# A change to a kernel

A Trainium2 kernel in Tile. Each change is traced through the code before it is run; then its result is given, and at the end why.

## The inputs

From the reference program:

~~~python
D_MODEL = 1024
BATCH = 1
SEQ = 256
DEPTH = 2
GRID_W = 64
CTX_LEN = 256
N_Q_HEADS = 8
N_KV_HEADS = 2
GQA_GROUP = N_Q_HEADS // N_KV_HEADS
HEAD_DIM = 64
WINDOW = 128
ATT_BLOCK = 128
ROPE_BASE = 10000.0
Q_DIM = N_Q_HEADS * HEAD_DIM
KV_DIM = N_KV_HEADS * HEAD_DIM
SG_GROUPS = 8
SG_HEAD = 64
SG_WIDTH = SG_GROUPS * SG_HEAD
SG_CHUNK = 128
EVEN_IN = Q_DIM + 2 * KV_DIM + 2 * SG_WIDTH
EVEN_MIX = Q_DIM + SG_WIDTH
CONV_WIDTH = D_MODEL
CONV_K = 3
N_GROUPS = 4
EXPERTS_PER_GROUP = 8
N_EXPERTS = N_GROUPS * EXPERTS_PER_GROUP
TOP_K_IN_GROUP = 2
EXPERT_HIDDEN = D_MODEL // 2
MOE_BLOCK = 128
N_EVEN = (DEPTH + 1) // 2
N_ODD = DEPTH // 2
EPS = 1e-6
NEG_INF = -1e30
FNET_GROUPS = 4
FNET_GROUP_DIM = 128
FNET_WIDTH = FNET_GROUPS * FNET_GROUP_DIM
NA_HEADS = 8
NA_HEAD_DIM = 64
NA_WIDTH = NA_HEADS * NA_HEAD_DIM
NA_KH = 8
NA_KW = 16
NA_SCALE = NA_HEAD_DIM ** -0.5
MLA_HEADS = 8
MLA_Q_LORA = 256
MLA_KV_LORA = 128
MLA_NOPE_DIM = 64
MLA_ROPE_DIM = 32
MLA_V_DIM = 64
def setup_inputs(seed=0):
    out = dict(first_inputs(seed))
    for name, value in second_inputs(seed + 1).items():
        if name != "x":
            out[name + "_2"] = value
    return out
def setup_inputs(seed=0):
    import zlib
    import numpy as np
    out = dict(_drawn_inputs(seed))
    spreads = {}
    factors = {'attn_sink': 8.0,
     'b_router_group': 8.0,
     'b_router_expert': 6.199,
     'c_ctx_2': 3.522,
     'ln_in_g_2': 2.775,
     'b_mod_2': 3.321,
     'mla_q_norm_g_2': 8.0,
     'mla_kv_norm_g_2': 8.0,
     'w_qr_2': 5.008,
     'na_rpb_2': 8.0}
    for name, (base, spread) in spreads.items():
        noise = np.random.default_rng([zlib.crc32(name.encode()), seed]).standard_normal(out[name].shape)
        drawn = base * np.exp(spread * noise) if base else spread * noise
        out[name] = jnp.asarray(drawn.astype(out[name].dtype))
    for name, factor in factors.items():
        out[name] = (out[name] * factor).astype(out[name].dtype)
    return out
~~~

## The kernel

This version passes the check below. Parts that the changes do not touch are left out, as marked.

~~~python
from contextlib import ExitStack
import numpy as np
import concourse.bass as bass
from concourse import mybir
from concourse.bass import ds
F32 = mybir.dt.float32
F32R = mybir.dt.float32r
I32 = mybir.dt.int32
U32 = mybir.dt.uint32
AF = mybir.ActivationFunctionType
OP = mybir.AluOpType
AX = mybir.AxisListType
PSUM = bass.MemoryType.PSUM
P, T, D, KJ, TOK = 128, 2, 1024, 8, 256
NEG = -1e30
CAP = 64
COLS = {}
def _cols_layout():
    off = 0
    items = [("c", 8), ("c_ctx", 8), ("c_2", 8), ("c_ctx_2", 8)]
    for l in range(2):
        items += [(f"b_ada{l}", 48), (f"g_norm1_{l}", 8), (f"g_norm2_{l}", 8), (f"b_mod{l}", 48),
                  (f"ln1_g{l}", 8), (f"ln1_b{l}", 8), (f"ln2_g{l}", 8), (f"ln2_b{l}", 8),
                  (f"g_q{l}", 2), (f"g_kv{l}", 1)]
    items += [("g_final", 8), ("ln_in_g", 8), ("ln_in_b", 8), ("conv", 24)]
    for n, w in items:
        COLS[n] = (off, w)
        off += w
    return off
NCOLS = _cols_layout()
def pack_cols(I):
    out = np.zeros((P, NCOLS), np.float32)
    def put(name, a):
        o, w = COLS[name]
        out[:, o:o + w] = a
    def pj(v):
        return np.asarray(v).reshape(P, -1)
    def cp(v):
        return np.asarray(v).reshape(-1, P).T
# ... lines 40 to 59 left out
def constants():
    C = {}
    C["ident"] = np.eye(P, dtype=np.float32)
    C["tri"] = np.triu(np.ones((P, P), np.float32), 1)
    rows = np.repeat(np.arange(4, dtype=np.float32), 64)
    cols = np.tile(np.arange(64, dtype=np.float32), 4)
    inv = (np.float32(10000.0) ** (-np.arange(16, dtype=np.float32) / np.float32(16))).astype(np.float32)
    ar, ac = rows[:, None] * inv, cols[:, None] * inv
    cos = np.concatenate([np.cos(ar), np.cos(ar), np.cos(ac), np.cos(ac)], -1)
    s = np.stack([np.sin(ar), np.sin(ac)], 1)
    sin = np.stack([-s, s], 1)
    rope = np.concatenate([cos, sin.reshape(TOK, 64)], -1).astype(np.float32)
    C["rope1"] = rope.reshape(T, P, 128).transpose(1, 0, 2).copy()
    q = np.arange(TOK)
    m = np.where(np.abs(q[None, :] - q[:, None]) <= 128, 0.0, NEG).astype(np.float32)
    C["mask1"] = m.reshape(T, P, TOK).transpose(1, 0, 2).copy()
    n = np.arange(TOK)
    a = 2 * np.pi * (np.outer(n, n) % TOK) / TOK
    cs = np.concatenate([np.cos(a), np.sin(a)], -1).astype(np.float32)
    C["dft_n"] = cs.reshape(T, P, 512).transpose(1, 0, 2).copy()
    d = np.arange(P)
    a = 2 * np.pi * (np.outer(d, d) % P) / P
    w = (TOK * P) ** -0.5
    C["dft_d"] = np.stack([np.cos(a) * w, -np.sin(a) * w], 1).astype(np.float32)
    inv = (np.float32(10000.0) ** (-np.arange(8, dtype=np.float32) / np.float32(8))).astype(np.float32)
    a = np.concatenate([rows[:, None] * inv, cols[:, None] * inv], -1)
    r2 = np.concatenate([np.cos(a), np.cos(a), -np.sin(a), np.sin(a)], -1).astype(np.float32)
    C["rope2"] = r2.reshape(T, P, 64).transpose(1, 0, 2).copy()
    iota = np.zeros((P, 256 + 40), np.float32)
    iota[:, :256] = np.arange(1, 257)
    iota[:, 256:288] = np.arange(32)
    iota[:, 288:296] = np.arange(8)
    C["iota"] = iota
    return C
BIG = ["x", "ctx", "w_ada", "w_in_even", "w_out_even", "w_in_odd", "w_out_odd", "w_gate", "w_up", "w_down"]
BIG2 = ["ctx_2", "w_mod_2", "w_in_2", "w_uq_2", "w_qr_2", "w_uk_2", "w_uv_2", "w_branch_2", "w_out_2",
        "w_ffn_gate_2", "w_ffn_up_2", "w_ffn_down_2"]
def rpb_layout(rpb):
    q = np.arange(TOK)
    r, c = q // 64, q % 64
    start = np.clip(c - 8, 0, 48)
    dr = r[None, :] - r[:, None] + 7
    dc = c[None, :] - c[:, None] + 15
    inside = (c[None, :] >= start[:, None]) & (c[None, :] < start[:, None] + 16)
    b = rpb[:, :, dr, np.where(inside, dc, 0)]
    b = np.where(inside, b, np.float32(NEG)).astype(np.float32)
    return np.ascontiguousarray(b.reshape(2, 8, T, P, TOK).transpose(0, 1, 3, 2, 4))
def host_arrays(I):
    H = {}
    for n in BIG:
        H[n] = np.ascontiguousarray(I[n])
    H["cols"] = pack_cols(I)
    H["w_r"] = np.ascontiguousarray(np.concatenate(
        [np.asarray(I["w_router_group"]), np.asarray(I["w_router_expert"])], -1))
# ... lines 114 to 127 left out
LIVE = {}
class Queue:
    def __init__(self, net, eng):
        self.net, self.eng = net, eng
    def __getattr__(self, name):
        f = getattr(self.eng, name)
        def call(*a, **k):
            r = f(*a, **k)
            self.net.used(r, [*a, *k.values()])
            return r
        return call
class Engines:
    def __init__(self, net, nc):
        for n in ("tensor", "vector", "scalar", "gpsimd", "sync"):
            setattr(self, n, Queue(net, getattr(nc, n)))
class Net:
    CLASSES = {"w": (8192, 6), "b8": (8192, 6), "b4": (4096, 10), "b2": (2048, 9), "b1": (1024, 8),
               "hi": (2048, 4), "lo": (2048, 4), "krT": (1024, 2), "sm": (256, 32)}
    BANKS = {"mm": 3, "sc": 2, "tr": 2, "po": 1}
    def __init__(self, tc, A, es):
        self.tc, self.A = tc, A
        self.nc = Engines(self, tc.nc)
        self.sb = es.enter_context(tc.tile_pool(name="sb", bufs=1))
        self.ps = es.enter_context(tc.tile_pool(name="ps", bufs=1, space=PSUM))
        self.dram = es.enter_context(tc.tile_pool(name="dram", bufs=1, space=bass.MemoryType.DRAM))
        self.fresh, self.first = {}, {}
        self.n = 0
        self.flip = 0
    def used(self, r, aps):
        self.step = getattr(self, "step", 0) + 1
        for ap in aps:
            name = getattr(getattr(ap, "tensor", None), "name", None)
            if name in LIVE:
                LIVE[name][1:] = [LIVE[name][1] or self.step, self.step]
            tag = self.fresh.pop(name, None)
            if tag is None:
                continue
            prev = self.first.get(tag)
            if prev is not None and prev != r.ins.name:
                self.tc.add_manual_dep(r.ins, prev, mybir.DependencyInfo(mybir.DependencyClass.NoSync,
                                                                        mybir.DependencyReason.SCHED_ONLY),
                                       reason="tiles of a tag in program order")
            self.first[tag] = r.ins.name
    def t(self, tag, shape, dt=F32, name=None):
        self.n += 1
        size, bufs = self.CLASSES[tag]
        assert int(np.prod(shape[1:])) * 4 <= size, (tag, shape)
        x = self.sb.tile(list(shape), dt, name=f"{name or tag}_{self.n}", tag=tag, bufs=bufs)
        self.fresh[x.tensor.name] = tag
        LIVE[x.tensor.name] = [tag, 0, 0]
        return x
    def keep(self, shape, name, dt=F32):
        return self.sb.tile(shape, dt, name=name, tag=name, bufs=1)
    def bank(self, tag="mm", shape=(P, 512), dt=F32):
        self.n += 1
        x = self.ps.tile(list(shape), dt, name=f"{tag}_{self.n}", tag=tag, bufs=self.BANKS[tag])
        self.fresh[x.tensor.name] = tag
        LIVE[x.tensor.name] = [tag, 0, 0]
        return x
    def w(self, shape):
        return self.t("w", shape)
    def b8(self, shape, dt=F32, name=None):
        return self.t("b8", shape, dt, name)
    def b4(self, shape, dt=F32, name=None):
        return self.t("b4", shape, dt, name)
    def b2(self, shape, dt=F32, name=None):
        return self.t("b2", shape, dt, name)
    def small(self, n, dt=F32, name=None):
        return self.t("sm", [P, n], dt, name)
    def evac(self, out, in_):
        self.flip ^= 1
        if self.flip:
            self.nc.scalar.activation(out, in_, AF.Copy)
        else:
            self.nc.vector.tensor_copy(out, in_)
    def evac_affine(self, out, in_, scale, bias):
        self.flip ^= 1
        if self.flip:
            self.nc.scalar.activation(out, in_, AF.Identity, bias=bias, scale=scale)
        else:
            self.nc.vector.tensor_scalar(out, in_, scale, bias, op0=OP.mult, op1=OP.add)
    def rsqrt(self, v, n):
        nc = self.nc
        i = self.small(n, I32)
        y, w, t = self.small(n), self.small(n), self.small(n)
        nc.vector.tensor_scalar(i, v.bitcast(I32), 1, -1, op0=OP.logical_shift_right, op1=OP.bitwise_xor)
        nc.vector.tensor_tensor(y.bitcast(I32), i, self.magic[:, :n], OP.add)
        nc.vector.tensor_scalar(w, v, -0.5, None, op0=OP.mult)
        for _ in range(3):
            nc.vector.tensor_tensor(t, y, y, OP.mult)
            nc.vector.tensor_tensor(t, t, w, OP.mult)
            nc.vector.scalar_tensor_tensor(y, t, 1.5, y, op0=OP.add, op1=OP.mult)
        return y
    def col(self, name):
        o, w = COLS[name]
        return self.cols[:, o:o + w]
    def load_consts(self):
        nc, A = self.nc, self.A
        self.cols = self.keep([P, NCOLS], "cols")
        nc.sync.dma_start(self.cols, A["cols"])
        self.ident = self.keep([P, P], "ident")
        nc.scalar.dma_start(self.ident, A["k_ident"])
        self.magic = self.keep([P, 4], "magic", I32)
        nc.gpsimd.memset(self.magic, 0x5f3759df + 1)
    def load_consts_late(self):
        nc, A = self.nc, self.A
        self.tri = self.keep([P, P], "tri")
        nc.scalar.dma_start(self.tri, A["k_tri"])
        self.ones = self.keep([P, P], "ones")
        nc.gpsimd.memset(self.ones, 1.0)
        self.iota = self.keep([P, 296], "iota")
        nc.scalar.dma_start(self.iota, A["k_iota"])
        self.rope1 = self.keep([P, T, 128], "rope1")
        nc.scalar.dma_start(self.rope1, A["k_rope1"])
        self.mask1 = self.keep([P, T, TOK], "mask1")
        nc.scalar.dma_start(self.mask1, A["k_mask1"])
        self.wr = self.keep([P, 2, 8, 36], "wr")
        for l in range(2):
            nc.scalar.dma_start(self.wr[:, l], A["w_r"][l].rearrange("(p j) n -> p j n", j=8))
        self.br = self.keep([P, 2, 36], "br")
        nc.scalar.dma_start(self.br, A["b_r"][None].to_broadcast([P, 2, 36]))
        self.sink = self.keep([P, 8], "sink")
        nc.scalar.dma_start(self.sink, A["sink"].to_broadcast([P, 8]))
        self.gsgu = self.keep([P, 512], "gsgu")
        nc.scalar.dma_start(self.gsgu, A["g_sgu"].to_broadcast([P, 512]))
    def silu_cols(self):
        nc = self.nc
        o = COLS["c"][0]
        c4 = self.cols[:, o:o + 32]
        t = self.small(32)
        nc.scalar.activation(t, c4, AF.Tanh, scale=0.5)
        s = self.small(32)
        nc.vector.scalar_tensor_tensor(s, t, 1.0, c4, op0=OP.add, op1=OP.mult)
        self.sT = []
        for b in range(2):
            st = self.keep([P, 8, 32], f"sT{b}")
            nc.vector.memset(st, 0.0)
            for i in range(2):
                nc.vector.tensor_scalar(st[:, :, i], s[:, 16 * b + 8 * i:16 * b + 8 * i + 8], 0.5, None, op0=OP.mult)
            self.sT.append(st)
    def mods(self, w, bias, b, name, groups=(0, 1, 2)):
        nc = self.nc
        mc = self.keep([P, 2, 6, 8], name)
        wv = w.rearrange("(p j) n -> p j n", j=8)
        for g in groups:
            ps = self.bank()
            for k in range(8):
                wt = self.w([P, 2, P, 2, 4])
                nc.sync.dma_start(wt.rearrange("p a b c d -> p (a b c d)"), wv[:, k, 2048 * g:2048 * g + 2048])
                for q in range(4):
                    nc.tensor.matmul(ps[32 * q:32 * q + 32, :], self.sT[b][:, k, :], wt[:, q // 2, :, q % 2, :],
                                     start=(k == 0), stop=(k == 7))
            m = self.b2([P, P, 4])
            nc.scalar.activation(m.rearrange("p a b -> p (a b)"), ps, AF.Copy)
            pt = self.bank("tr", (P, 4, 4, 32))
            for r in range(4):
                nc.tensor.transpose(pt[:, r].rearrange("p a b -> p (a b)"), m[:, :, r], self.ident)
            for s in range(2):
                nc.vector.tensor_tensor(
# ... lines 287 to 290 left out
    def bcast(self, col, add=None):
        nc = self.nc
        g = self.b4([P, P, 8], name="bc")
        for h in range(2):
            pt = self.bank("tr", (P, 4, P))
            for r in range(4):
                j = 4 * h + r
                nc.tensor.transpose(pt[:, r], col[:, j:j + 1].to_broadcast([P, P]), self.ident)
            if add is None:
                self.evac(g[:, :, 4 * h:4 * h + 4], pt.rearrange("p r q -> p q r"))
            else:
                nc.vector.tensor_scalar(g[:, :, 4 * h:4 * h + 4], pt.rearrange("p r q -> p q r"), add, None, op0=OP.add)
        return g.rearrange("p a b -> p (a b)")
    def rms(self, x, n, eps):
        nc = self.nc
        ss = self.small(T)
        for t in range(T):
            junk = self.b4([P, n], name="junk")
            nc.scalar.activation(junk, x[:, t], AF.Square, scale=float(n) ** -0.5, accum_out=ss[:, t:t + 1])
        v = self.small(T)
        nc.vector.tensor_scalar(v, ss, eps, None, op0=OP.add)
        return self.rsqrt(v, T)
    def normed(self, x, rstd, out):
        for t in range(T):
            self.nc.vector.tensor_scalar(out[:, t], x[:, t], rstd[:, t:t + 1], None, op0=OP.mult)
    def to_T(self, x, out, scale=None, bias=None):
        nc = self.nc
        xv = x.rearrange("p t (q j) -> p t j q", j=8)
        for jj in range(4):
# ... lines 320 to 325 left out
            else:
                for a in range(2):
                    j = 2 * jj + a
                    self.evac_affine(out[:, j, :], pt[:, a, :], scale[:, j:j + 1], bias[:, j:j + 1])
    def scale_col(self, sc, g):
        o = self.small(8)
        self.nc.vector.scalar_tensor_tensor(o, sc, 1.0, g, op0=OP.add, op1=OP.mult)
        return o
    def load_w(self, w, c0, n, order="pj", K=1024, r3=False, q=None):
        nc = self.nc
        kj = K // P
# ... lines 337 to 339 left out
        for k0 in range(0, kj, step):
# ... lines 341 to 351 left out
    def split(self, x):
        hi, lo = self.t("hi", x.shape, F32R), self.t("lo", x.shape, F32R)
        self.nc.scalar.activation(hi, x, AF.Copy)
        self.nc.vector.tensor_tensor(lo, x, hi.bitcast(F32), OP.subtract)
        return hi, lo
    @staticmethod
    def passes(l, r):
        if len(l) == 1:
            return [(l[0], r[0])]
        return [(l[0], r[0]), (l[0], r[1]), (l[1], r[0])]
    def accumulate(self, out, terms):
        mm = [p for l, r in terms for p in self.passes(l, r)]
        for i, (l, r) in enumerate(mm):
            self.nc.tensor.matmul(out, l, r, start=(i == 0), stop=(i == len(mm) - 1))
    def dense_tok(self, hT, t, W, n):
        ps = self.bank()
        self.accumulate(ps[:, :n], [(tuple(h[:, k, P * t:P * t + P] for h in hT), w) for k, w in enumerate(W)])
        return ps
    def dense_ch(self, hT, W, m0):
        ps = self.bank()
        self.accumulate(ps[:, :TOK], [(tuple(x[:, m0:m0 + P] for x in w), tuple(h[:, k, :] for h in hT))
                                      for k, w in enumerate(W)])
        return ps
    def interleaved(self, groups):
        last = len(groups[0][1]) - 1
        for k in range(last + 1):
            for out, terms in groups:
                mm = self.passes(*terms[k])
                for i, (l, r) in enumerate(mm):
                    self.nc.tensor.matmul(out, l, r, start=(k == 0 and i == 0), stop=(k == last and i == len(mm) - 1))
    def all_tok(self, hT, w, c0, n, r3, done, order="pj", K=1024):
        step = 256 if r3 else 512
        for c in range(0, n, step):
            m = min(step, n - c)
            W = self.load_w(w, c0 + c, m, order, K, r3)
            pss = [self.bank()[:, :m] for _ in range(T)]
            self.interleaved([(pss[t], [(tuple(h[:, k, P * t:P * t + P] for h in hT), x) for k, x in enumerate(W)])
                              for t in range(T)])
            for t in range(T):
                done(t, c, m, pss[t])
    def all_ch(self, hT, w, c0, n, r3, done, order="pj", K=1024):
        step = 256 if r3 else 512
        for c in range(0, n, step):
            W = self.load_w(w, c0 + c, step, order, K, r3)
            for m in range(0, step, 256):
                pss = [self.bank()[:, :TOK] for _ in range(2)]
                self.interleaved([(pss[i], [(tuple(x[:, m + P * i:m + P * i + P] for x in W[k]),
                                             tuple(h[:, k, :] for h in hT)) for k in range(len(W))])
                                  for i in range(2)])
                for i in range(2):
                    done((c + m) // P + i, pss[i])
    def attend(self, H, nk, score, V, yT, add=None, sink=None, scale=1.0):
        nc = self.nc
        NKC = nk // P
# ... lines 406 to 457 left out
        nc, A = self.nc, self.A
# ... lines 459 to 471 left out
        hT, hcT = self.b8([P, 8, TOK], name="hT"), self.b8([P, 8, TOK], name="hcT")
# ... lines 473 to 483 left out
        hT = self.b8([P, 8, TOK], name="hT")
# ... lines 485 to 491 left out
    def residual(self, lat, yT, W, gate):
        nc = self.nc
        for t in range(T):
            for h in range(2):
                ps = self.dense_tok((yT,), t, W[h], 512)
                m = self.b2([P, 512], name="mix")
                s = slice(512 * h, 512 * h + 512)
                nc.vector.tensor_tensor(m, ps, gate[:, s], OP.mult)
                nc.gpsimd.tensor_tensor(lat[:, t, s], lat[:, t, s], m, OP.add)
    def rope_first(self, out, src, t, ng, nh):
        nc = self.nc
        n = ng * nh * 64
# ... lines 504 to 514 left out
        nc.vector.tensor_tensor(ov, ov, tmp.rearrange("p (g c d) -> p g c d", g=ng, d=64), OP.add)
    def even_mixer(self, hT, hcT, attT):
        nc, A = self.nc, self.A
        w = A["w_in_even"][0]
# ... lines 519 to 533 left out
        for i, src in enumerate((hcT, hT)):
# ... lines 535 to 544 left out
        pt = self.bank("tr", (P, 4, P))
# ... lines 546 to 549 left out
        def score(ps, h, t):
            g, c = divmod(h, 4)
            nc.tensor.matmul(ps, qT[64 * g:64 * g + 64, c, P * t:P * t + P], kTf[64 * g:64 * g + 64, :],
                             start=True, stop=True)
# ... lines 554 to 563 left out
        mv = self.small(2 * T)
# ... lines 565 to 570 left out
        for t in range(T):
            nc.vector.tensor_scalar(z[:, t], z[:, t], mv[:, 2 * t:2 * t + 1], rs[:, t:t + 1],
                                    op0=OP.subtract, op1=OP.mult)
            nc.vector.tensor_tensor(z[:, t], z[:, t], self.gsgu, OP.mult)
        wsp = self.b4([P, 8, P], name="wsp")
        nc.scalar.dma_start(wsp, A["w_spT"])
        bsp = self.b2([P, 4, P], name="bsp")
        nc.scalar.dma_start(bsp, A["b_spb"])
        for c in range(4):
            pu = self.dense_ch((hT,), Wu, P * c)
            u = self.b2([P, T, P], name="u")
            nc.scalar.activation(u.rearrange("p t i -> p (t i)"), pu[:, :TOK], AF.Gelu)
            pg = self.bank("mm", (P, T, P))
            for t in range(T):
                for a in range(2):
                    h = 2 * c + a
                    nc.tensor.matmul(pg[64 * a:64 * a + 64, t], z[:, t, 64 * h:64 * h + 64], wsp[:, h, :],
                                     start=True, stop=True)
            sg = self.b2([P, T, P], name="sg")
            nc.vector.tensor_tensor(sg, pg, bsp[:, c][:, None].to_broadcast([P, T, P]), OP.add)
            nc.vector.tensor_tensor(attT[:, 4 + c, :], sg.rearrange("p t i -> p (t i)"),
                                    u.rearrange("p t i -> p (t i)"), OP.mult)
    def conv_mixer(self, hT, oc):
        nc, A = self.nc, self.A
        w = A["w_in_odd"][0]
        cw = self.col("conv").rearrange("p (k j) -> p k j", k=3)
        for half in range(2):
# ... lines 598 to 600 left out
            for cc in range(4):
                j = 4 * half + cc
                px = self.dense_ch((hT,), Wx, P * cc)
                xt = self.b2([P, TOK], name="xt")
                nc.scalar.activation(xt, px[:, :TOK], AF.Copy)
                pc = self.dense_ch((hT,), Wc, P * cc)
                y = self.b2([P, TOK + 2], name="y")
                nc.gpsimd.memset(y[:, 0:1], 0.0)
                nc.gpsimd.memset(y[:, TOK + 1:TOK + 2], 0.0)
                nc.vector.tensor_tensor(y[:, 1:TOK + 1], pc[:, :TOK], xt, OP.mult)
                cv = self.b2([P, TOK], name="cv")
                nc.vector.tensor_scalar(cv, y[:, 0:TOK], cw[:, 0, j:j + 1], None, op0=OP.mult)
                for k in (1, 2):
                    nc.vector.scalar_tensor_tensor(cv, y[:, k:k + TOK], cw[:, k, j:j + 1], cv, op0=OP.mult, op1=OP.add)
                pb = self.dense_ch((hT,), Wb, P * cc)
                nc.vector.tensor_tensor(oc[:, j, :], pb[:, :TOK], cv, OP.mult)
    def moe(self, l, lat, mc):
        nc, A = self.nc, self.A
        r = self.rms(lat, D, 1e-6)
        xh = self.b8([P, T, D], name="xh")
        self.normed(lat, r, xh)
        h2T = self.b8([P, 8, TOK], name="h2T")
        scale, shift = self.scale_col(mc[:, 0, 4], self.col(f"g_norm2_{l}")), mc[:, 0, 3]
        self.to_T(xh, h2T, scale, shift)
        At = self.small(T * 32, name="At")
        Wt = self.small(T * 32, name="Wt")
        for t in range(T):
            ps = self.bank("tr", (P, 512))
            for k in range(8):
                nc.tensor.matmul(ps[:, :36], h2T[:, k, P * t:P * t + P], self.wr[:, l, k, :],
                                 start=(k == 0), stop=(k == 7))
            lg = self.small(40, name="lg")
            nc.vector.memset(lg[:, 4:8], NEG)
            nc.vector.tensor_tensor(lg[:, 0:4], ps[:, 0:4], self.br[:, l, 0:4], OP.add)
            nc.vector.tensor_tensor(lg[:, 8:40], ps[:, 4:36], self.br[:, l, 4:36], OP.add)
            mx, mi = self.small(8, name="mx"), self.small(8, U32, name="mi")
            nc.vector.max(mx, lg[:, 0:8])
            nc.vector.max_index(mi, mx, lg[:, 0:8])
            q = self.small(16, name="q")
            nc.vector.tensor_scalar(q[:, 0:1], mx[:, 0:1], -1.0, None, op0=OP.mult)
            ex = self.small(4, name="ex")
            nc.scalar.activation(ex, lg[:, 0:4], AF.Exp, bias=q[:, 0:1], accum_out=q[:, 1:2])
            nc.vector.reciprocal(q[:, 2:3], q[:, 1:2])
            nc.vector.tensor_copy(q[:, 3:4], mi[:, 0:1])
            oh = self.small(4, name="oh")
            nc.vector.tensor_scalar(oh, self.iota[:, 256:260], q[:, 3:4], None, op0=OP.is_equal)
            es = self.small(8, name="es")
            nc.vector.tensor_scalar(es, lg[:, 8:16], oh[:, 0:1], None, op0=OP.mult)
            for g in range(1, 4):
                nc.vector.scalar_tensor_tensor(es, lg[:, 8 + 8 * g:16 + 8 * g], oh[:, g:g + 1], es,
                                               op0=OP.mult, op1=OP.add)
            mx2, mi2 = self.small(8, name="mx2"), self.small(8, U32, name="mi2")
            nc.vector.max(mx2, es)
            nc.vector.max_index(mi2, mx2, es)
            nc.vector.tensor_copy(q[:, 4:6], mi2[:, 0:2])
            nc.vector.tensor_scalar(q[:, 6:7], q[:, 3:4], 8.0, None, op0=OP.mult)
            nc.vector.tensor_scalar(q[:, 4:6], q[:, 4:6], q[:, 6:7], None, op0=OP.add)
            nc.vector.tensor_scalar(q[:, 7:8], mx2[:, 0:1], -1.0, None, op0=OP.mult)
            nc.scalar.activation(q[:, 9:10], mx2[:, 1:2], AF.Exp, bias=q[:, 7:8])
            nc.vector.tensor_scalar(q[:, 10:11], q[:, 9:10], 1.0, None, op0=OP.add)
            nc.vector.reciprocal(q[:, 11:12], q[:, 10:11])
            nc.vector.tensor_tensor(q[:, 12:13], q[:, 11:12], q[:, 2:3], OP.mult)
            nc.vector.tensor_tensor(q[:, 13:14], q[:, 12:13], q[:, 9:10], OP.mult)
            a, w = At[:, 32 * t:32 * t + 32], Wt[:, 32 * t:32 * t + 32]
            e32 = self.iota[:, 256:288]
            nc.vector.tensor_scalar(a, e32, q[:, 4:5], None, op0=OP.is_equal)
            nc.vector.scalar_tensor_tensor(a, e32, q[:, 5:6], a, op0=OP.is_equal, op1=OP.add)
            nc.vector.tensor_scalar(w, e32, q[:, 4:5], q[:, 12:13], op0=OP.is_equal, op1=OP.mult)
            w2 = self.small(32, name="w2")
            nc.vector.tensor_scalar(w2, e32, q[:, 5:6], q[:, 13:14], op0=OP.is_equal, op1=OP.mult)
            nc.vector.tensor_tensor(w, w, w2, OP.add)
        pp = self.bank("tr", (P, 512))
        nc.tensor.matmul(pp[:, 0:32], self.tri, At[:, 0:32], start=True, stop=True)
        nc.tensor.matmul(pp[:, 32:64], self.ones, At[:, 0:32], start=True, stop=False)
        nc.tensor.matmul(pp[:, 32:64], self.tri, At[:, 32:64], start=False, stop=True)
        pos = self.small(T * 32, name="pos")
        nc.vector.scalar_tensor_tensor(pos, pp[:, 0:64], 1.0, At, op0=OP.add, op1=OP.mult)
        xhi, xlo = self.b8([P, T, D], F32R, name="xhi"), self.b8([P, T, D], F32R, name="xlo")
        for t in range(T):
            nc.scalar.activation(xhi[:, t], xh[:, t], AF.Copy)
            nc.vector.tensor_tensor(xlo[:, t], xh[:, t], xhi[:, t].bitcast(F32), OP.subtract)
        acc = self.b8([P, T, D], name="acc")
        for g in range(8):
            dd = self.b2([P, T, 4, CAP], F32R, name="dd")
            dw = self.b2([P, T, 4, CAP], name="dw")
            for t in range(T):
                pv = pos[:, 32 * t + 4 * g:32 * t + 4 * g + 4][:, :, None].to_broadcast([P, 4, CAP])
                wv = Wt[:, 32 * t + 4 * g:32 * t + 4 * g + 4][:, :, None].to_broadcast([P, 4, CAP])
                nc.vector.tensor_tensor(dd[:, t], self.iota[:, :CAP][:, None, :].to_broadcast([P, 4, CAP]), pv,
                                        OP.is_equal)
                nc.vector.tensor_tensor(dw[:, t], dd[:, t].bitcast(F32), wv, OP.mult)
            xg = self.b8([P, 8, 4 * CAP], name="xg")
            for jj in range(4):
                ps = self.bank("mm", (P, 2, 4 * CAP))
                for a in range(2):
                    j = 2 * jj + a
                    n = 0
                    for t in range(T):
                        for src in (xhi, xlo):
                            nc.tensor.matmul(ps[:, a], src[:, t].rearrange("p (q j) -> p j q", j=8)[:, j],
                                             dd[:, t].rearrange("p e s -> p (e s)"), start=(n == 0), stop=(n == 3))
                            n += 1
                    self.evac_affine(xg[:, j, :], ps[:, a], scale[:, j:j + 1], shift[:, j:j + 1])
            ys = []
            for pr in range(2):
                e0 = 4 * g + 2 * pr
                wg, wu, wd = {}, {}, {}
                for m, dst in ((A["w_gate"], wg), (A["w_up"], wu)):
                    for k0 in range(0, 8, 4):
                        for e in range(2):
                            wt = self.w([P, 4, 512])
                            nc.sync.dma_start(wt, m[l, e0 + e].rearrange("(p j) n -> p j n", j=8)[:, k0:k0 + 4])
                            for i in range(4):
                                dst[e, k0 + i] = wt[:, i]
                for c0 in range(0, 4, 2):
                    for e in range(2):
                        wt = self.w([P, 2, 1024])
                        nc.sync.dma_start(wt, A["w_down"][l, e0 + e].rearrange("(p c) n -> p c n", c=4)[:, c0:c0 + 2])
                        for i in range(2):
                            wd[e, c0 + i] = wt[:, i]
                pg, pu = self.bank("sc"), self.bank("sc")
                for ps, ww in ((pg, wg), (pu, wu)):
                    for k in range(8):
                        for e in range(2):
                            s0 = CAP * (2 * pr + e)
                            nc.tensor.matmul(ps[64 * e:64 * e + 64, :], xg[:, k, s0:s0 + CAP], ww[e, k],
                                             start=(k == 0), stop=(k == 7))
                hid = self.b2([P, 512], name="hid")
                nc.scalar.activation(hid, pg, AF.Tanh, scale=0.5)
                nc.vector.scalar_tensor_tensor(hid, hid, 1.0, pg, op0=OP.add, op1=OP.mult)
                nc.vector.scalar_tensor_tensor(hid, hid, 0.5, pu, op0=OP.mult, op1=OP.mult)
                pt = self.bank("tr", (P, 4, P))
                hv = hid.rearrange("p (q c) -> p c q", c=4)
                for c in range(4):
                    nc.tensor.transpose(pt[:, c], hv[:, c], self.ident)
                hT = self.b2([P, 4, P], name="hidT")
                nc.scalar.activation(hT, pt, AF.Copy)
                y = self.b4([P, 2, 512], name="y")
                for h in range(2):
                    py = self.bank()
                    for c in range(4):
                        for e in range(2):
                            nc.tensor.matmul(py[64 * e:64 * e + 64, :], hT[:, c, 64 * e:64 * e + 64],
                                             wd[e, c][:, 512 * h:512 * h + 512], start=(c == 0), stop=(c == 3))
                    self.evac(y[:, h], py)
                pt = self.bank("po", (P, T, P))
                for t in range(T):
                    nc.tensor.transpose(pt[:, t], dw[:, t, 2 * pr:2 * pr + 2].rearrange("p e s -> p (e s)"), self.ident)
                dT = self.b2([P, T, P], name="dT")
                nc.vector.tensor_copy(dT, pt)
                ys.append((y, dT))
            for t in range(T):
                for h in range(2):
                    ps = self.bank()
                    for i, (y, dT) in enumerate(ys):
                        nc.tensor.matmul(ps, dT[:, t], y[:, h], start=(i == 0), stop=(i == 1))
                    s = slice(512 * h, 512 * h + 512)
                    if g == 0:
                        nc.vector.tensor_copy(acc[:, t, s], ps)
                    else:
                        nc.vector.tensor_tensor(acc[:, t, s], ps, acc[:, t, s], OP.add)
        gate = self.bcast(mc[:, 0, 5])
        for t in range(T):
            nc.vector.tensor_tensor(acc[:, t], acc[:, t], gate, OP.mult)
            nc.vector.tensor_tensor(lat[:, t], lat[:, t], acc[:, t], OP.add)
    def load_consts_second(self):
        nc, A = self.nc, self.A
        self.dft_d = self.keep([P, 2, P], "dft_d")
        nc.scalar.dma_start(self.dft_d, A["k_dft_d"])
        self.rope2 = self.keep([P, T, 64], "rope2")
        nc.scalar.dma_start(self.rope2, A["k_rope2"])
    def ln_hat(self, x, out, eps=1e-5):
        nc = self.nc
        st = self.small(2 * T * 6)
        mv = self.small(2 * T)
        sv = st.rearrange("p (t c k) -> p t c k", t=T, c=2)
        for t in range(T):
            for c in range(2):
                nc.vector.bn_stats(sv[:, t, c], x[:, t, 512 * c:512 * c + 512])
            nc.vector.bn_aggr(mv[:, 2 * t:2 * t + 2], sv[:, t])
        v = self.small(T)
        nc.vector.tensor_scalar(v, mv.rearrange("p (t k) -> p k t", k=2)[:, 1], eps, None, op0=OP.add)
        r = self.rsqrt(v, T)
        for t in range(T):
            nc.vector.tensor_scalar(out[:, t], x[:, t], mv[:, 2 * t:2 * t + 1], r[:, t:t + 1],
                                    op0=OP.subtract, op1=OP.mult)
    def affine_cols(self, g, b, sc, sh):
        nc = self.nc
        s, o = self.small(8), self.small(8)
        nc.vector.scalar_tensor_tensor(s, sc, 1.0, g, op0=OP.add, op1=OP.mult)
        nc.vector.scalar_tensor_tensor(o, sc, 1.0, b, op0=OP.add, op1=OP.mult)
        nc.vector.tensor_tensor(o, o, sh, OP.add)
        return s, o
    def operand_T(self, x, s, o, r3):
        if not r3:
            f = self.b8([P, 8, TOK], name="aT")
            self.to_T(x, f, s, o)
            return (f,)
        nc = self.nc
        hi, lo = self.b8([P, 8, TOK], F32R, name="aThi"), self.b8([P, 8, TOK], F32R, name="aTlo")
        xv = x.rearrange("p t (q j) -> p t j q", j=8)
        for jj in range(4):
            pt = self.bank("tr", (P, 2, TOK))
            for a in range(2):
                j = 2 * jj + a
                for t in range(T):
                    nc.tensor.transpose(pt[:, a, P * t:P * t + P], xv[:, t, j, :], self.ident)
                f = self.t("b1", [P, TOK])
                nc.vector.tensor_scalar(f, pt[:, a], s[:, j:j + 1], o[:, j:j + 1], op0=OP.mult, op1=OP.add)
                self.split_into(f, hi[:, j], lo[:, j])
        return hi, lo
    def split_into(self, x, hi, lo):
        self.nc.scalar.activation(hi, x, AF.Copy)
        self.nc.vector.tensor_tensor(lo, x, hi.bitcast(F32), OP.subtract)
    def scaled_rows(self, xh, g, b, factor):
        nc = self.nc
        gb, bb = self.bcast(g), self.bcast(b)
        out = self.b8([P, T, D], name="res")
        for t in range(T):
            nc.vector.scalar_tensor_tensor(out[:, t], xh[:, t], factor, gb, op0=OP.mult, op1=OP.mult)
            nc.vector.scalar_tensor_tensor(out[:, t], bb, factor, out[:, t], op0=OP.mult, op1=OP.add)
        return out
    def rope_second(self, out, src, t, nh):
        nc = self.nc
        cos, sin = self.rope2[:, t, :32], self.rope2[:, t, 32:]
        tmp = self.b2([P, nh, 32], name="rt2")
        nc.vector.tensor_tensor(out, src, cos[:, None, :].to_broadcast([P, nh, 32]), OP.mult)
        for b in range(2):
            nc.vector.tensor_tensor(tmp[:, :, 16 * b:16 * b + 16], src[:, :, 16 - 16 * b:32 - 16 * b],
                                    sin[:, 16 * b:16 * b + 16][:, None, :].to_broadcast([P, nh, 16]), OP.mult)
        nc.vector.tensor_tensor(out, out, tmp, OP.add)
    def rms_rows(self, x, n):
        nc = self.nc
        ss = self.small(T)
        for t in range(T):
            junk = self.b2([P, n], name="junk")
            nc.scalar.activation(junk, x[:, t], AF.Square, scale=float(n) ** -0.5, accum_out=ss[:, t:t + 1])
        v = self.small(T)
        nc.vector.tensor_scalar(v, ss, 1e-5, None, op0=OP.add)
        r = self.rsqrt(v, T)
        for t in range(T):
            nc.vector.tensor_scalar(x[:, t], x[:, t], r[:, t:t + 1], None, op0=OP.mult)
    def project_na(self, l, aT, r3, kv):
        nc, A = self.nc, self.A
        w = A["w_in_2"][l]
        self.all_ch(aT, w, 1024, 512, r3, lambda c, ps: self.evac(kv["nkT"][:, c], ps))
        self.all_tok(aT, w, 1536, 512, r3, lambda t, c, n, ps: self.evac(kv["nv"][:, t, c:c + n], ps))
    def project_mla(self, l, aT, r3, rope, kv):
        nc, A = self.nc, self.A
# ... lines 850 to 861 left out
        pt = self.bank("tr", (P, 2, TOK))
# ... lines 863 to 871 left out
    KV = ({"nkT": (4, TOK), "nv": (T, 512)}, {"knT": (4, TOK), "krT": (1, TOK), "v": (T, 512)})
    def kv_tiles(self, i):
        return {n: self.t("krT" if n == "krT" else "b4", [P, *sh], name=n) for n, sh in self.KV[i].items()}
    def kv_store(self, i, kv, name):
        out = {}
        for n, sh in self.KV[i].items():
            out[n] = self.dram.tile([P, *sh], F32, name=name + n, tag=name + n, bufs=1)
            self.nc.scalar.dma_start(out[n], kv[n])
        return out
    def kv_fetch(self, i, stored):
        kv = self.kv_tiles(i)
        for n in self.KV[i]:
            self.nc.scalar.dma_start(kv[n], stored[n])
        return kv
    def kv_both(self, l, i, aT, r3, lat, ctx):
        own = self.kv_tiles(i)
        if i == 0:
            self.project_na(l, aT, r3, own)
        else:
            self.project_mla(l, aT, r3, lat, own)
        if lat:
            return [own, self.kv_fetch(i, ctx[i])], None
        return [own], self.kv_store(i, own, f"c{l}")
    def parts(self, y, r3):
        if not r3:
            return (y,)
        hi, lo = self.b4([P, 4, TOK], F32R, name="yhi"), self.b4([P, 4, TOK], F32R, name="ylo")
        self.split_into(y, hi, lo)
        return hi, lo
    def mixer2(self, l, aT, r3, ctx, lat):
        nc, A = self.nc, self.A
# ... lines 903 to 908 left out
        def score(ps, h, t):
            r = slice(64 * (h % 2), 64 * (h % 2) + 64)
            for i, kv in enumerate(kvs):
                nc.tensor.matmul(ps[:, TOK * i:TOK * i + TOK], nqT[r, h // 2, P * t:P * t + P], kv["nkT"][r, h // 2, :],
                                 start=True, stop=True)
# ... lines 914 to 916 left out
            def bias(h, t):
                if t == 0:
                    bt[h] = self.b2([P, T, TOK], name="rpb")
                    nc.scalar.dma_start(bt[h], A["rpb"][l, h])
                return bt[h][:, t]
# ... lines 922 to 929 left out
        pt = self.bank("tr", (P, 2, TOK))
# ... lines 931 to 952 left out
        def score2(ps, h, t):
            r = slice(64 * (h % 2), 64 * (h % 2) + 64)
            r2 = slice(32 * (h % 4), 32 * (h % 4) + 32)
            for i, kv in enumerate(kvs2):
                o = ps[:, TOK * i:TOK * i + TOK]
                nc.tensor.matmul(o, qnT[r, h // 2, P * t:P * t + P], kv["knT"][r, h // 2, :], start=True, stop=False)
                nc.tensor.matmul(o, qrT[r2, h // 4, P * t:P * t + P], kv["krT"][r2, 0, :], start=False, stop=True,
                                 tile_position=(32 * (h % 4), 0))
# ... lines 961 to 1004 left out
    def after(self, ps, t, c, n, res, gate):
        nc = self.nc
        m = self.b2([P, n], name="mix")
        nc.vector.tensor_tensor(m, ps, gate[:, c:c + n], OP.mult)
        nc.gpsimd.tensor_tensor(res[:, t, c:c + n], res[:, t, c:c + n], m, OP.add)
    def gate_rows(self, g, factor):
        nc = self.nc
        o = self.small(8)
        nc.vector.tensor_scalar(o, g, 1.0, factor, op0=OP.add, op1=OP.mult)
        return self.bcast(o)
    def layer2(self, l, xh, gb, mc, s, r3, ctx, lat, last):
        nc, A = self.nc, self.A
        alpha = float(np.float32(4.0 ** 0.25))
        sc, o = self.affine_cols(gb[0], gb[1], mc[:, s, 1], mc[:, s, 0])
# ... lines 1019 to 1029 left out
        sc, o = self.affine_cols(g1, b1, mc[:, s, 4], mc[:, s, 3])
# ... lines 1031 to 1034 left out
        NF = 22
# ... lines 1036 to 1068 left out
        return stored, xh2
    def load_rows(self, w, c0, n, r3):
        wt = self.w([P, n, 1024])
        self.nc.sync.dma_start(wt, w.rearrange("(c p) n -> p c n", p=P)[:, c0:c0 + n])
        if not r3:
            return [[(wt[:, i, 512 * h:512 * h + 512],) for h in range(2)] for i in range(n)]
        return [[self.split(wt[:, i, 512 * h:512 * h + 512]) for h in range(2)] for i in range(n)]
    def second_block(self, lat, out):
        nc, A = self.nc, self.A
# ... lines 1078 to 1086 left out
        kv1, _ = self.layer2(1, xc, gb0, mc[1], 1, False, None, False, True)
# ... lines 1088 to 1094 left out
        _, xh = self.layer2(0, xh, gin, mc[0], 0, True, kv0, True, False)
        _, xh = self.layer2(1, xh, gb0, mc[1], 0, True, kv1, True, True)
        y = self.scaled_rows(xh, self.col("ln2_g1"), self.col("ln2_b1"), 1.0)
        nc.sync.dma_start(out[0].rearrange("(t p) d -> p t d", p=P), y)
def build(tc, A, out, stage=None):
    with ExitStack() as es:
        N = Net(tc, A, es)
        lat = N.first_block()
        if stage == "first":
            tc.nc.sync.dma_start(out[0].rearrange("(t p) d -> p t d", p=P), lat)
            return
        N.second_block(lat, out)
def kernel(**inputs):
# ... lines 1108 to 1111 left out
    H = host_arrays(inputs)
    arrays, args = {}, {}
    for name, a in H.items():
        arrays[f"in_{name}_dram"] = a
        args[name] = nc.dram_tensor(f"in_{name}_dram", a.shape, mybir.dt.from_np(a.dtype), kind="ExternalInput").ap()
    out = nc.dram_tensor("out_0_dram", (1, 256, 1024), F32, kind="ExternalOutput").ap()
# ... lines 1118 to 1122 left out
~~~

## The check

Each version is built for the chip and then run in the instruction-level simulator with its race detector on. The run must end, and the outputs must be finite and agree with the reference within bounds. A version can fail by a data race, a semaphore race, a deadlock, NaN or inf, wrong values, a read of memory that it has not written, or a refusal by the build. The simulator fills memory that was never written with NaN and refuses most reads of bytes that still belong to an earlier tile. Tile gives a tile its slot at its first write; tiles of one tag take their slots in the order in which the code first writes them, while other ready work may be reordered; a deadlock over slots is found when the kernel is built. The race detector takes semaphore waits and drains, with what follows from them, as order. Queue order serves between TensorE's matmuls and transposes, except in the row-tile case below; on another engine it does not order a compute instruction's write after an earlier compute instruction's read, whatever the distance. It also counts as data races, when nothing orders them, two engines on one PSUM bank and 32-partition quadrant, reads included; two matmuls from different row tiles of one tiling mode into one bank and quadrant; and two Pool instructions in which different Q7 cores both read or both write the same 16 partitions, the cores being counted from each operand's start partition. A wait on an engine's compute instruction covers its earlier compute instructions. Most reads of SBUF or PSUM bytes last written under another tensor's name are refused, padding included.

## Change 1, to the kernel above

~~~diff
--- before.py
+++ after.py
@@ -85,10 +85,9 @@
     a = np.concatenate([rows[:, None] * inv, cols[:, None] * inv], -1)
     r2 = np.concatenate([np.cos(a), np.cos(a), -np.sin(a), np.sin(a)], -1).astype(np.float32)
     C["rope2"] = r2.reshape(T, P, 64).transpose(1, 0, 2).copy()
-    iota = np.zeros((P, 256 + 40), np.float32)
-    iota[:, :256] = np.arange(1, 257)
-    iota[:, 256:288] = np.arange(32)
-    iota[:, 288:296] = np.arange(8)
+    iota = np.zeros((P, 352), np.float32)
+    iota[:, :320] = np.arange(1, 321)
+    iota[:, 320:352] = np.arange(32)
     C["iota"] = iota
     return C
 BIG = ["x", "ctx", "w_ada", "w_in_even", "w_out_even", "w_in_odd", "w_out_odd", "w_gate", "w_up", "w_down"]
@@ -151,6 +150,7 @@
         self.ps = es.enter_context(tc.tile_pool(name="ps", bufs=1, space=PSUM))
         self.dram = es.enter_context(tc.tile_pool(name="dram", bufs=1, space=bass.MemoryType.DRAM))
         self.fresh, self.first = {}, {}
+        self.ordered = True
         self.n = 0
         self.flip = 0
     def used(self, r, aps):
@@ -173,7 +173,8 @@
         size, bufs = self.CLASSES[tag]
         assert int(np.prod(shape[1:])) * 4 <= size, (tag, shape)
         x = self.sb.tile(list(shape), dt, name=f"{name or tag}_{self.n}", tag=tag, bufs=bufs)
-        self.fresh[x.tensor.name] = tag
+        if self.ordered:
+            self.fresh[x.tensor.name] = tag
         LIVE[x.tensor.name] = [tag, 0, 0]
         return x
     def keep(self, shape, name, dt=F32):
@@ -181,7 +182,8 @@
     def bank(self, tag="mm", shape=(P, 512), dt=F32):
         self.n += 1
         x = self.ps.tile(list(shape), dt, name=f"{tag}_{self.n}", tag=tag, bufs=self.BANKS[tag])
-        self.fresh[x.tensor.name] = tag
+        if self.ordered:
+            self.fresh[x.tensor.name] = tag
         LIVE[x.tensor.name] = [tag, 0, 0]
         return x
     def w(self, shape):
@@ -235,7 +237,7 @@
         nc.scalar.dma_start(self.tri, A["k_tri"])
         self.ones = self.keep([P, P], "ones")
         nc.gpsimd.memset(self.ones, 1.0)
-        self.iota = self.keep([P, 296], "iota")
+        self.iota = self.keep([P, 352], "iota")
         nc.scalar.dma_start(self.iota, A["k_iota"])
         self.rope1 = self.keep([P, T, 128], "rope1")
         nc.scalar.dma_start(self.rope1, A["k_rope1"])
@@ -643,7 +645,7 @@
             nc.vector.reciprocal(q[:, 2:3], q[:, 1:2])
             nc.vector.tensor_copy(q[:, 3:4], mi[:, 0:1])
             oh = self.small(4, name="oh")
-            nc.vector.tensor_scalar(oh, self.iota[:, 256:260], q[:, 3:4], None, op0=OP.is_equal)
+            nc.vector.tensor_scalar(oh, self.iota[:, 320:324], q[:, 3:4], None, op0=OP.is_equal)
             es = self.small(8, name="es")
             nc.vector.tensor_scalar(es, lg[:, 8:16], oh[:, 0:1], None, op0=OP.mult)
             for g in range(1, 4):
@@ -662,7 +664,7 @@
             nc.vector.tensor_tensor(q[:, 12:13], q[:, 11:12], q[:, 2:3], OP.mult)
             nc.vector.tensor_tensor(q[:, 13:14], q[:, 12:13], q[:, 9:10], OP.mult)
             a, w = At[:, 32 * t:32 * t + 32], Wt[:, 32 * t:32 * t + 32]
-            e32 = self.iota[:, 256:288]
+            e32 = self.iota[:, 320:352]
             nc.vector.tensor_scalar(a, e32, q[:, 4:5], None, op0=OP.is_equal)
             nc.vector.scalar_tensor_tensor(a, e32, q[:, 5:6], a, op0=OP.is_equal, op1=OP.add)
             nc.vector.tensor_scalar(w, e32, q[:, 4:5], q[:, 12:13], op0=OP.is_equal, op1=OP.mult)
@@ -680,6 +682,9 @@
             nc.scalar.activation(xhi[:, t], xh[:, t], AF.Copy)
             nc.vector.tensor_tensor(xlo[:, t], xh[:, t], xhi[:, t].bitcast(F32), OP.subtract)
         acc = self.b8([P, T, D], name="acc")
+        nc.gpsimd.memset(acc, 0.0)
+        cnt = self.counts(At)
+        self.moe_rest(l, cnt, pos, Wt, xhi, xlo, scale, shift, acc)
         for g in range(8):
             dd = self.b2([P, T, 4, CAP], F32R, name="dd")
             dw = self.b2([P, T, 4, CAP], name="dw")
@@ -755,14 +760,95 @@
                     for i, (y, dT) in enumerate(ys):
                         nc.tensor.matmul(ps, dT[:, t], y[:, h], start=(i == 0), stop=(i == 1))
                     s = slice(512 * h, 512 * h + 512)
-                    if g == 0:
-                        nc.vector.tensor_copy(acc[:, t, s], ps)
-                    else:
-                        nc.vector.tensor_tensor(acc[:, t, s], ps, acc[:, t, s], OP.add)
+                    nc.vector.tensor_tensor(acc[:, t, s], ps, acc[:, t, s], OP.add)
         gate = self.bcast(mc[:, 0, 5])
         for t in range(T):
             nc.vector.tensor_tensor(acc[:, t], acc[:, t], gate, OP.mult)
             nc.vector.tensor_tensor(lat[:, t], lat[:, t], acc[:, t], OP.add)
+    def counts(self, At):
+        nc = self.nc
+        pp = self.bank("tr")
+        for t in range(T):
+            nc.tensor.matmul(pp[:, :32], self.ones, At[:, 32 * t:32 * t + 32], start=(t == 0), stop=(t == T - 1))
+        c = self.small(33, name="cnt")
+        nc.vector.tensor_copy(c[:, :32], pp[:, :32])
+        nc.vector.reduce_max(c[:, 32:33], c[:, :32], axis=AX.X)
+        ci = self.small(33, I32, name="cnti")
+        nc.vector.tensor_copy(ci, c)
+        return ci
+    def moe_rest(self, l, cnt, pos, Wt, xhi, xlo, scale, shift, acc):
+        tc, raw = self.tc, self.tc.nc
+        self.ordered = False
+        most = raw.values_load(cnt[0:1, 32:33], min_val=0, max_val=TOK)
+        with tc.If(most > CAP):
+            with tc.For_i(0, 32, 1) as e:
+                n = raw.values_load(cnt[0:1, ds(e, 1)], min_val=0, max_val=TOK)
+                with tc.If(n > CAP):
+                    self.expert_window(l, e, CAP, pos, Wt, xhi, xlo, scale, shift, acc)
+                with tc.If(n > CAP + P):
+                    self.expert_window(l, e, CAP + P, pos, Wt, xhi, xlo, scale, shift, acc)
+        self.ordered = True
+    def expert_window(self, l, e, s0, pos, Wt, xhi, xlo, scale, shift, acc):
+        nc, A = self.nc, self.A
+        dd = self.t("b2", [P, T, P], F32R, name="odd")
+        dw = self.t("b2", [P, T, P], name="odw")
+        cols = self.small(4, name="ocol")
+        nc.vector.tensor_copy(cols[:, 0:2][:, :, None], pos.rearrange("p (t e) -> p t e", t=T)[:, :, ds(e, 1)])
+        nc.vector.tensor_copy(cols[:, 2:4][:, :, None], Wt.rearrange("p (t e) -> p t e", t=T)[:, :, ds(e, 1)])
+        for t in range(T):
+            nc.vector.tensor_scalar(dd[:, t], self.iota[:, s0:s0 + P], cols[:, t:t + 1], None, op0=OP.is_equal)
+            nc.vector.tensor_scalar(dw[:, t], dd[:, t].bitcast(F32), cols[:, 2 + t:3 + t], None, op0=OP.mult)
+        xg = self.b4([P, 8, P], name="oxg")
+        for j in range(8):
+            ps = self.bank()
+            n = 0
+            for t in range(T):
+                for src in (xhi, xlo):
+                    nc.tensor.matmul(ps[:, :P], src[:, t].rearrange("p (q j) -> p j q", j=8)[:, j], dd[:, t],
+                                     start=(n == 0), stop=(n == 3))
+                    n += 1
+            self.evac_affine(xg[:, j], ps[:, :P], scale[:, j:j + 1], shift[:, j:j + 1])
+        pg, pu = self.bank("sc"), self.bank("sc")
+        for m, ps in ((A["w_gate"], pg), (A["w_up"], pu)):
+            mv = m[l].rearrange("e (p j) n -> p e j n", j=8)
+            for k0 in range(0, 8, 4):
+                wt = self.b8([P, 4, 512], name="ow")
+                nc.sync.dma_start(wt[:, None], mv[:, ds(e, 1), k0:k0 + 4])
+                for i in range(4):
+                    nc.tensor.matmul(ps, xg[:, k0 + i], wt[:, i], start=(k0 + i == 0), stop=(k0 + i == 7))
+        hid = self.t("b2", [P, 512], name="ohid")
+        nc.scalar.activation(hid, pg, AF.Tanh, scale=0.5)
+        nc.vector.scalar_tensor_tensor(hid, hid, 1.0, pg, op0=OP.add, op1=OP.mult)
+        nc.vector.scalar_tensor_tensor(hid, hid, 0.5, pu, op0=OP.mult, op1=OP.mult)
+        pt = self.bank("tr", (P, 4, P))
+        hv = hid.rearrange("p (q c) -> p c q", c=4)
+        for c in range(4):
+            nc.tensor.transpose(pt[:, c], hv[:, c], self.ident)
+        hT = self.t("b2", [P, 4, P], name="ohT")
+        nc.scalar.activation(hT, pt, AF.Copy)
+        pys = [self.bank(), self.bank()]
+        mv = A["w_down"][l].rearrange("e (p c) n -> p e c n", c=4)
+        for c0 in range(0, 4, 2):
+            wt = self.b8([P, 2, 1024], name="ow")
+            nc.sync.dma_start(wt[:, None], mv[:, ds(e, 1), c0:c0 + 2])
+            for i in range(2):
+                for h in range(2):
+                    nc.tensor.matmul(pys[h], hT[:, c0 + i], wt[:, i, 512 * h:512 * h + 512],
+                                     start=(c0 + i == 0), stop=(c0 + i == 3))
+        y = self.b4([P, 2, 512], name="oy")
+        for h in range(2):
+            nc.vector.tensor_copy(y[:, h], pys[h])
+        pt = self.bank("tr", (P, T, P))
+        for t in range(T):
+            nc.tensor.transpose(pt[:, t], dw[:, t], self.ident)
+        dT = self.t("b2", [P, T, P], name="odT")
+        nc.vector.tensor_copy(dT, pt)
+        for t in range(T):
+            for h in range(2):
+                ps = self.bank()
+                nc.tensor.matmul(ps, dT[:, t], y[:, h], start=True, stop=True)
+                s = slice(512 * h, 512 * h + 512)
+                nc.vector.tensor_tensor(acc[:, t, s], ps, acc[:, t, s], OP.add)
     def load_consts_second(self):
         nc, A = self.nc, self.A
         self.dft_d = self.keep([P, 2, P], "dft_d")
~~~

### Trace

1. Hunks in order.
- `iota`: host array and kept tile grow from 296 to 352 columns; 0..319 hold 1..320, 320..351 hold 0..31.
- `self.ordered`: gates the `fresh` registration in `t` and `bank`.
- `oh` and `e32` read columns 320:324 and 320:352.
- `acc`: GpSimd memset, then `counts`, then `moe_rest`, all before the `g` loop.
- The `g == 0` copy into `acc` becomes an add.
- `counts`: one "tr" bank, two "sm" tiles of 33 columns.
- `moe_rest`: `values_load`, `If`, `For_i` over 32 experts, two inner `If`s.
- `expert_window`: tags b2, b4, b8, sm, banks mm, sc, tr, register-offset reads and DMAs.

2. Iota indices. `iota[:, :CAP]` still holds 1..64. Columns 320:324 hold 0..3 and 320:352 hold 0..31, the values the old 256:260 and 256:288 held. The dropped `arange(8)` at 288:296 has no printed reader. `attend`, `first_block` and the other partly omitted functions may read `iota` or hold tiles, and are not guessed at. The tile grows by 224 bytes per partition; the SBUF total cannot be formed from the printed lines.

3. Windows. `pos` is (earlier tokens routed to the expert + 1) times `At`, so it runs 1..256, or 0 where unrouted. The main loop matches 1..64. The window with `s0 = 64` reads columns 64..191, values 65..192. The window with `s0 = 192` reads columns 192..319, values 193..320, ending exactly before the 0..31 block. Does a zero `pos` match a slot? No window contains 0. The three ranges are disjoint and reach 256. The guards `n > 64` and `n > 192` fit them.

4. `counts`. `ones.T @ At[:, 0:32]` with `start=True`, then `At[:, 32:64]` with `stop=True`, gives the per-expert count on all 128 partitions. Column 32 is the maximum. 33 × 4 = 132 bytes fits the 256-byte "sm" class. All 33 columns of `c` are written before `tensor_copy(ci, c)`. The counts are whole numbers up to 256, so the int32 conversion is exact. `cnt[0:1, ds(e, 1)]` with e = 0, 15 and 31 stays in columns 0..31.

5. `acc`. Who writes it first? `nc.gpsimd.memset(acc, 0.0)` covers the whole [P, 2, 1024] tile in SBUF, which GpSimd may write. The window adds and the `g = 0` add then read zeros or earlier sums. Each add has one PSUM input, `ps`, which is the limit the Trainium skill's page "PSUM — Partial Sum Buffer" gives for VectorE. Memset and adds are tracked accesses of one tile, so Tile places the cross-engine waits. Dropping the `g == 0` copy removes no wait.

6. b8 slots, six in all. Live across `moe_rest`: `xhi`, `xlo`, `acc`, which is three. `xh` ends at the split and `h2T` ends at the router matmuls. `lat` comes from omitted lines and would make four if it is a b8 tile. The passing loop already holds those plus `xg`, so at least one slot is free. Each `ow` tile is 4 × 512 × 4 = 8192 bytes or 2 × 1024 × 4 = 8192 bytes, exactly the class size. Can the six `ow` tiles of a window starve each other? Each is released after its own four matmuls. All six DMAs are written on `sync` in the order their matmuls are written on TensorE. With registration off, Tile still gives the `ow` tiles their slots in the order in which the code first writes them. The scheduler orders other ready work by priority, and the earlier DMAs are ready at the same point, so the printed lines give no forced cycle.

7. mm banks, three in all. The gather takes eight banks in turn, each freed by `evac_affine`. `pys` holds two, and the final four `ps` follow. Could the final `ps` occupy banks before `pys`? A slot comes at first write, and `matmul(ps, dT[:, t], y[:, h])` needs `y`, which is copied from `pys`. Could `pys` take banks before the gather ends? Its matmuls need `hT`, which depends on all of `xg`. The data dependencies force the order between these groups that `ordered` would have given.

8. sc, tr and the remaining classes. `pg` and `pu` use both sc banks and are freed by the `hid` chain. The two `pt` tiles use both tr banks; the `counts` bank has its last reader before the `If`. The `dw` transpose can run early and still leaves one tr bank. The window holds five b2 tiles of nine (`dd`, `dw`, `hid`, `hT`, `dT`), each at most 2048 bytes. It holds two b4 tiles of ten at 4096 bytes each. Live sm tiles are `pos`, `Wt`, `scale`, `cnti` and `ocol`, far below 32.

9. Accumulation groups. The gather runs n = 0..3 into `ps[:, :P]` with `start` on the first. Gate and up run k = 0..7 in separate banks, 128 × 512 fp32, one bank each. The down projection interleaves `pys[0]` and `pys[1]`; they are two live tiles in different banks, so neither `start` clears the other's bits. `pg` is read by ScalarE and then VectorE; the second read depends on `hid`, which the first writes.

10. Layouts and operands. `xg[:, j]` holds channel p·8 + j, matching `"e (p j) n -> p e j n"`. `hv[:, c]` selects hidden column q·4 + c, matching `"e (p c) n -> p e c n"`. `wt[:, None]` is [P, 1, 4, 512] against `mv[:, ds(e, 1), k0:k0 + 4]` of the same shape, fp32 to fp32, so no cast is asked of the sync queue. Empty slots get `xg = shift` and a finite `y`, and their rows of `dT` are zero. `cols` columns 0..3 are all written before use as pointer scalars. The register offset `ds(e, 1)` lies on the free dimension of `pos` and `Wt`, 4-byte elements in SBUF. `dd` is written as F32R by VectorE and used as the moving operand against F32R `xhi` and `xlo`.

11. Ordering edges across the branch. Tiles created while `ordered` is false are never in `fresh`, so `used` adds no manual edge inside the `If`. `first` keeps the instructions from before it; the first `dd`, `xg` and banks of the `g` loop chain to those, which always execute. Setting the flag back precedes the `g` loop.

12. The register reads. `values_load` goes through `raw`, and reads `cnti` after the VectorE copy. `cnti` is a pool tile, and its slot is reused later by other sm tiles. Whether these sequencer loads are tracked like other reads is decided in the builder; the Trainium skill does not say. The same holds for nesting `If`, `For_i` and `If` with tile allocation inside. The default back edge drains and barriers all engines, which orders trip e against trip e + 1.

13. Weighing. No step reaches a certain fault: indices, coverage, layouts and slot counts close. What stays open is builder behaviour: a refusal of the nested control flow or register-offset operands first, then a slot deadlock with registration off, then a race on `cnti`. The riskiest new access is the add into `acc` from inside the conditional loop, closed by `nc.gpsimd.memset(acc, 0.0)` and the tracked dependency on that tile. The version is expected to pass.

Verdict before the run: it passes the check (chance of passing: 62 in 100).

### Result

The version deadlocked.

~~~text
DeadlockException: Deadlock detected!
Tile w_358_1755 (needed by I-1756, InstDMACopy from kernel.py::134) is waiting for a slot of tag 'w' of pool 'sb' (bufs=6); all of that tag's slots are held by w_352_1743, w_353_1745, w_354_1747, w_355_1749, w_356_1751, w_357_1753.
Tile ow_295_1493 (needed by I-1405, BassTileConditionalBlock from kernel.py::783) is waiting for a slot of tag 'b8' of pool 'sb' (bufs=6); only 4 of that tag's slots are held (by acc_277_1381, lat_1_69, xhi_275_1375, xlo_276_1376), but this control-flow block can't start until as many are free as its body uses.
If the tiles on a line above must be live at the same time, raise bufs= for their tag or give some of them another tag.
  line 1204, in kernel: with _tile.TileContext(nc) as tc:
~~~

## Trying a fix

The second line of the message names the fault. `ow_295` is the first weight tile of the first `expert_window`, and its outer conditional block waits for `b8` slots. Of six, four are held by `lat_1`, `xhi_275`, `xlo_276` and `acc_277`, all needed across the block. Two are free, but a block starts only when as many are free as its body uses, so the body counts more than two. Step 6 of the trace assumed slots would pass from tile to tile while the body runs. The first line follows: `w_352` to `w_357` are the first six of eight gate and up tiles of `g = 0`, `pr = 0`, likely held because that trip is stuck behind the block. The repair can take the block's `b8` demand away. The pool has no spare slot count to rely on, and `w` is prefetched by the later loop. One `b8` buffer written before the branch and reused inside, as `acc` is, supplies it.

~~~diff
--- before.py
+++ after.py
@@ -779,4 +779,6 @@
     def moe_rest(self, l, cnt, pos, Wt, xhi, xlo, scale, shift, acc):
         tc, raw = self.tc, self.tc.nc
+        ow = self.b8([P, 2048], name="ow")
+        self.nc.gpsimd.memset(ow, 0.0)
         self.ordered = False
         most = raw.values_load(cnt[0:1, 32:33], min_val=0, max_val=TOK)
@@ -785,9 +787,9 @@
                 n = raw.values_load(cnt[0:1, ds(e, 1)], min_val=0, max_val=TOK)
                 with tc.If(n > CAP):
-                    self.expert_window(l, e, CAP, pos, Wt, xhi, xlo, scale, shift, acc)
+                    self.expert_window(l, e, CAP, pos, Wt, xhi, xlo, scale, shift, acc, ow)
                 with tc.If(n > CAP + P):
-                    self.expert_window(l, e, CAP + P, pos, Wt, xhi, xlo, scale, shift, acc)
+                    self.expert_window(l, e, CAP + P, pos, Wt, xhi, xlo, scale, shift, acc, ow)
         self.ordered = True
-    def expert_window(self, l, e, s0, pos, Wt, xhi, xlo, scale, shift, acc):
+    def expert_window(self, l, e, s0, pos, Wt, xhi, xlo, scale, shift, acc, ow):
         nc, A = self.nc, self.A
         dd = self.t("b2", [P, T, P], F32R, name="odd")
@@ -813,5 +815,5 @@
             mv = m[l].rearrange("e (p j) n -> p e j n", j=8)
             for k0 in range(0, 8, 4):
-                wt = self.b8([P, 4, 512], name="ow")
+                wt = ow.rearrange("p (j n) -> p j n", j=4)
                 nc.sync.dma_start(wt[:, None], mv[:, ds(e, 1), k0:k0 + 4])
                 for i in range(4):
@@ -830,5 +832,5 @@
         mv = A["w_down"][l].rearrange("e (p c) n -> p e c n", c=4)
         for c0 in range(0, 4, 2):
-            wt = self.b8([P, 2, 1024], name="ow")
+            wt = ow.rearrange("p (c n) -> p c n", c=2)
             nc.sync.dma_start(wt[:, None], mv[:, ds(e, 1), c0:c0 + 2])
             for i in range(2):
~~~

The body now creates no `b8` tile, so the block asks for none. Five slots are held across it and the sixth stays open for `xg` of the `g` loop, so gather banks can drain. Each reload of `ow` waits for the matmuls that read it, and every element read is loaded first. The remaining risk is the block's demand on `mm`, `sc` or `b2`, which later work might hold, and register reads or nested control flow not yet simulated. A pass is somewhat likelier than not. Chance of passing: 62 in 100.

The patched version passed the check.

The pass confirms that the block's demand on `b8` was the fault, and it clears the `mm`, `sc` and `b2` demands that the forecast feared; the patched version was not run on a chip. It does not show how many slots the block had asked for. The patch cures the fault. It gives up the overlap of one `ow` load with matmuls that still read the buffer. Enough `b8` slots for all the tiles of the body beside those live across the block would also do, if SBUF had room.

## Why change 1 failed

The rule that decides the case comes from the message: a control-flow block starts only when as many slots of a tag are free as its body uses. The slots that the body uses must therefore be free beside those of the tiles that live across the block, none of which can be released first. Before the change no such block stood in `moe`, and each weight tile took a slot as one came free.

On a chip. The build stops while the instructions are being ordered, so no program exists and nothing reaches a chip.

The trace in hindsight. Step 6 reached the right tag and closed it wrongly: "the printed lines give no forced cycle." Tile schedules an `If` body as one unit, and the body has to find its slots before it starts. Printed lines gave three live `b8` tiles and twelve `ow` tiles in the body against six slots, enough to keep the question open without `lat`.

Steps 7 and 8 count slots within one window in the same way, and for their tags the result held. The patched version still creates ten `b2` tiles in the body against nine slots and 28 `mm` tiles against three banks, and it passes. So the demand is not simply the number of tiles created; some reuse inside the body is allowed for.

Step 13's claim that the "slot counts close" was false for `b8`. It also tied the slot deadlock to "registration off". The patched version keeps `self.ordered = False`, the nested control flow, the `ds(e, 1)` operands and both `values_load` reads of `cnt`, so none of those alone caused the deadlock. Step 13 also chose the add into `acc` as the riskiest access, and no fault was reported there. The printed result does not show whether any expert had more than `CAP` tokens, so it does not show that a window was executed.

To carry over. When a change creates pool tiles inside `tc.If` or `tc.For_i`, count for each tag the tiles created in the whole body, every traced branch included, against `bufs` minus the tiles live across the block. If they fit, and no work that waits for the block can take those slots first, the body's demand on the tag is met. If they do not fit, the question stays open, since tiles may or may not share slots inside the body. Do not assume that they rotate through whatever slot is free. A tile first written before the block and reused inside adds nothing to the body's demand, but it holds one slot across the block.
